# A change to a kernel

A Trainium2 kernel in Tile. Each change is traced through the code before it is run; then its result is given, and at the end why.

## The inputs

From the reference program:

~~~python
D_MODEL = 1024
BATCH = 1
SEQ = 1024
DEPTH = 2
N_MIXERS = 2
N_CONV_LAYERS = (DEPTH + 1) // 2
N_ATTN_LAYERS = DEPTH // 2
WIDTH = D_MODEL
N_PROJ = 4
CONV_K = 3
N_DIFF_HEADS = 8
HEAD_DIM = 64
V_DIM = 2 * HEAD_DIM
N_MAPS = 2 * N_DIFF_HEADS
NUM_BUCKETS = 32
MAX_EXACT = NUM_BUCKETS // 2
REL_MAX_DIST = 128
Q_BLOCK = 128
RMS_EPS = 1e-6
kernel_name = "hybrid_shortconv_diffattn_trunk"
_drawn_inputs = setup_inputs
def setup_inputs(seed: int = 0) -> dict:
    key = jax.random.key(seed)
    ks = jax.random.split(key, 13)
    f32 = jnp.float32
    x = jax.random.normal(ks[0], (BATCH, SEQ, D_MODEL), f32)
    norm_g = 1.0 + 0.02 * jax.random.normal(ks[1], (DEPTH, D_MODEL), f32)
    w_in = jax.random.normal(ks[2], (DEPTH, D_MODEL, N_PROJ * WIDTH), f32) * D_MODEL ** -0.5
    w_out = jax.random.normal(ks[3], (DEPTH, WIDTH, D_MODEL), f32) * WIDTH ** -0.5
    conv_w = jax.random.normal(ks[4], (N_CONV_LAYERS, WIDTH, CONV_K), f32) * CONV_K ** -0.5
    lambda_q1 = 0.1 * jax.random.normal(ks[5], (N_ATTN_LAYERS, HEAD_DIM), f32)
    lambda_k1 = 0.1 * jax.random.normal(ks[6], (N_ATTN_LAYERS, HEAD_DIM), f32)
    lambda_q2 = 0.1 * jax.random.normal(ks[7], (N_ATTN_LAYERS, HEAD_DIM), f32)
    lambda_k2 = 0.1 * jax.random.normal(ks[8], (N_ATTN_LAYERS, HEAD_DIM), f32)
    subln_g = 1.0 + 0.02 * jax.random.normal(ks[9], (N_ATTN_LAYERS, V_DIM), f32)
    rel_bias = 0.5 * jax.random.normal(ks[10], (NUM_BUCKETS, N_MAPS), f32)
    final_g = 1.0 + 0.02 * jax.random.normal(ks[11], (D_MODEL,), f32)
    return {"x": x, "norm_g": norm_g, "w_in": w_in, "w_out": w_out, "conv_w": conv_w,
            "lambda_q1": lambda_q1, "lambda_k1": lambda_k1, "lambda_q2": lambda_q2,
            "lambda_k2": lambda_k2, "subln_g": subln_g, "rel_bias": rel_bias,
            "final_g": final_g}
def setup_inputs(seed=0):
    import zlib
    import numpy as np
    out = dict(_drawn_inputs(seed))
    spreads = {}
    factors = {'lambda_q1': 64.0,
     'lambda_q2': 3.051,
     'lambda_k2': 4.731,
     'subln_g': 21.768,
     'final_g': 8.003}
    for name, (base, spread) in spreads.items():
        noise = np.random.default_rng([zlib.crc32(name.encode()), seed]).standard_normal(out[name].shape)
        drawn = base * np.exp(spread * noise) if base else spread * noise
        out[name] = __import__('jax').numpy.asarray(drawn.astype(out[name].dtype))
    for name, factor in factors.items():
        out[name] = (out[name] * factor).astype(out[name].dtype)
    return out
~~~

## The kernel

This version passes the check below.

~~~python
import math
from contextlib import ExitStack
import numpy as np
import concourse.bass as bass
import concourse.tile as tile
from concourse import mybir
from concourse._compat import with_exitstack
from concourse.masks import make_identity
F32 = mybir.dt.float32
F32R = mybir.dt.float32r
F16 = mybir.dt.float16
BF16 = mybir.dt.bfloat16
I32 = mybir.dt.int32
AF = mybir.ActivationFunctionType
ALU = mybir.AluOpType
AX = mybir.AxisListType.X
PSUM = bass.MemoryType.PSUM
DRAM = bass.MemoryType.DRAM
P = 128
D = 1024
S = 1024
KC = D // P
NH = 8
HD = 64
NMAPS = 16
NBUCK = 32
EPS = 1e-6
LAM_INIT = 0.8 - 0.6 * math.exp(-0.3)
MASK = -3.0e38
STRIP = 384
class Ring:
    def __init__(self, pool, tags):
        self.pool, self.tags, self.n = pool, tags, 0
    def tile(self, shape, dtype, name):
        tag = self.tags[self.n % len(self.tags)]
        self.n += 1
        return self.pool.tile(shape, dtype, tag=tag, name=name)
@with_exitstack
def trunk(ctx: ExitStack, tc: tile.TileContext, a: dict, out: bass.AP):
    nc = tc.nc
    V, A, G, T = nc.vector, nc.scalar, nc.gpsimd, nc.tensor
    dma = nc.sync.dma_start
    def f(t):
        return t.bitcast(F32)
    const = ctx.enter_context(tc.tile_pool(name="const", bufs=1))
    xp = ctx.enter_context(tc.tile_pool(name="xp", bufs=KC))
    wp = ctx.enter_context(tc.tile_pool(name="wp", bufs=1))
    sl = ctx.enter_context(tc.tile_pool(name="sl", bufs=1))
    sm = ctx.enter_context(tc.tile_pool(name="sm", bufs=1))
    dram = ctx.enter_context(tc.tile_pool(name="dram", bufs=1, space=DRAM))
    psm = ctx.enter_context(tc.tile_pool(name="psm", bufs=3, space=PSUM))
    pss = ctx.enter_context(tc.tile_pool(name="pss", bufs=2, space=PSUM))
    psa = ctx.enter_context(tc.tile_pool(name="psa", bufs=1, space=PSUM))
    WARM = 10
    def ring(name, n):
        return Ring(sl, [f"{name}{i}" for i in range(n)])
    r_k, r_q, r_v, r_z = ring("k", 4), ring("q", 5), ring("v", 4), ring("z", 2)
    r_p1, r_p2, r_w = ring("pa", 5), ring("pb", 3), ring("w", 1)
    y_tags = r_k.tags + r_q.tags + r_v.tags + r_p2.tags
    free = r_z.tags + r_p1.tags + r_w.tags
    g_sb = const.tile([P, 2, KC], F32, name="g_sb")
    dma(out=g_sb, in_=a["norm_g"])
    ident = const.tile([P, P], F32, name="ident")
    ones_r = const.tile([P, P], F32R, name="ones_r")
    ones = f(ones_r)
    ones16 = const.tile([P, 1], BF16, name="ones16")
    neghalf = const.tile([P, KC], F32, name="neghalf")
    cw = const.tile([P, KC, 3], F32, name="cw")
    fg = const.tile([P, KC], F32, name="fg")
    gsub = const.tile([P, 1], F32, name="gsub")
    rcol = const.tile([P, KC], F32, name="rcol")
    r_bc = const.tile([P, S], F32, name="r_bc")
    def constants():
        make_identity(nc, ident)
        V.memset(neghalf, 1.0)
        V.tensor_copy(out=ones_r, in_=neghalf[:, 0:1].to_broadcast([P, P]))
        V.memset(ones16, 1.0)
        V.memset(neghalf, -0.5)
        dma(out=cw, in_=a["conv_w"])
        V.tensor_scalar(out=cw, in0=cw, scalar1=0.5, scalar2=None, op0=ALU.mult)
        dma(out=fg, in_=a["final_g"])
        dma(out=gsub, in_=a["subln_g"])
        V.tensor_scalar(out=gsub, in0=gsub, scalar1=0.5 * (1.0 - LAM_INIT), scalar2=None, op0=ALU.mult)
    zero = sl.tile([P, 512], F16, tag=free[0], name="zero")
    V.memset(zero, 0.0)
    warm = psa.tile([P, 512], F32, tag="av", name="warm")
    for i in range(WARM):
        T.matmul(warm, lhsT=zero[:, :P], rhs=zero, start=True, stop=True)
    def unit(src, dst=None, raw=None, gain=None):
        wr = wp.tile([P, D], F32, tag="wr", bufs=1, name="wr") if raw is None else raw
        dma(out=wr, in_=src)
        wh, wl = dst or [wp.tile([P, D], F32R, tag=t, bufs=2, name=t) for t in ("wh", "wl")]
        with tc.high_priority():
            if gain is None:
                A.activation(out=wh, in_=wr, func=AF.Copy)
                G.tensor_tensor(out=wl, in0=wr, in1=f(wh), op=ALU.subtract)
            else:
                A.activation(out=wh, in_=wr, func=AF.Copy, scale=gain)
                V.scalar_tensor_tensor(out=wl, in0=wr, scalar=gain, in1=f(wh), op0=ALU.mult, op1=ALU.subtract)
        return wh, wl
    def mm3(ps, wh, wl, rh, rl, ranges, ks=range(KC)):
        for k in ks:
            s = slice(k * P, (k + 1) * P)
            for w, r in ((wh, rh), (wh, rl), (wl, rh)):
                for o, t, n in ranges:
                    T.matmul(ps[:, o:o + n], lhsT=w[:, s], rhs=r[k][:, t:t + n],
                             start=(k == 0 and r is rh and w is wh), stop=(k == KC - 1 and w is wl))
    HALF = (slice(0, 512), slice(512, 1024))
    FULL = ((0, 0, 512), (512, 512, 512))
    def new_x():
        xh = [xp.tile([P, S], F32R, tag="xh", name=f"xh{k}") for k in range(KC)]
        xl = [xp.tile([P, S], F32R, tag="xl", name=f"xl{k}") for k in range(KC)]
        return xh, xl
    def bf16_parts(sq, r1, r2, engs):
        def upper(t):
            return t.bitcast(BF16).rearrange("p (n two) -> p n two", two=2)[:, :, 1]
        engs[0].tensor_tensor(out=r1, in0=sq, in1=upper(sq), op=ALU.subtract)
        engs[1].tensor_tensor(out=r2, in0=r1, in1=upper(r1), op=ALU.subtract)
        return upper(sq), upper(r1), r2
    def col_sums(parts, n):
        cps = psa.tile([P, 512], F32, tag="av", name="cps")
        one = ones[:, 0:1] if parts[0].dtype == F32 else ones16
        for b in range(n):
            for i, part in enumerate(parts):
                T.matmul(cps[:, b:b + 1], lhsT=part[:, b * P:(b + 1) * P], rhs=one,
                         start=(i == 0), stop=(i == len(parts) - 1))
        return cps[:, :n]
    def norm_cols(sqs, n, rdst, tmp=None):
        if tmp:
            for sq in sqs[1:]:
                V.tensor_tensor(out=sqs[0], in0=sqs[0], in1=sq, op=ALU.add)
            sqs = bf16_parts(sqs[0], *tmp, (V, V))
        cps = col_sums(sqs, n)
        ms = const.tile([P, KC], F32, tag="ms", bufs=1, name="ms")
        V.tensor_scalar(out=ms[:, :n], in0=cps, scalar1=1.0 / D, scalar2=EPS, op0=ALU.mult, op1=ALU.add)
        G.tensor_tensor(out=rdst, in0=ms[:, :n], in1=neghalf[:, :n], op=ALU.pow)
    def spread(r, tiles, eng):
        n = r.shape[-1]
        rh = const.tile([P, 2, 4], F32R, tag="rh", bufs=2, name="rh")
        rh, rl = rh[:, 0, :n], rh[:, 1, :n]
        eng.tensor_copy(out=rh, in_=r)
        eng.tensor_tensor(out=rl, in0=r, in1=f(rh), op=ALU.subtract)
        for src, dg in zip((rh, rl), tiles):
            eng.tensor_tensor(out=dg, in0=ident.unsqueeze(1).to_broadcast([P, n, P]),
                              in1=f(src).unsqueeze(2).to_broadcast([P, n, P]), op=ALU.mult)
    def rows(tiles, n, at=None):
        pool, tag = at or (psa, "av")
        bps = pool.tile([P, 512], F32, tag=tag, name="bps")
        for i, dg in enumerate(tiles):
            T.matmul(bps[:, :n * P], lhsT=ones_r, rhs=dg.rearrange("p a b -> p (a b)"), start=(i == 0), stop=(i == 1))
        return bps[:, :n * P]
    def norm_rows(rsrc, dst, n, tags):
        for b0 in range(0, n, 4):
            nb = min(4, n - b0)
            dgs = sl.tile([P, 2, nb, P], F32R, tag=tags[b0 // 4 % len(tags)], name="dg")
            dgs = dgs[:, 0], dgs[:, 1]
            spread(rsrc[:, b0:b0 + nb], dgs, V)
            bps = rows(dgs, nb, (psm, "mm") if b0 else None)
            if dst is not None:
                A.activation(out=dst[:, b0 * P:(b0 + nb) * P], in_=bps, func=AF.Copy)
        return bps
    x2d = dram.tile([KC, P, S], F32, name="x2d")
    rrd = dram.tile([NH, 2, 512], F32, name="rrd")
    yd = dram.tile([NH, 2, P, 512], F32, name="yd")
    stripd = dram.tile([NMAPS, STRIP], F32, name="stripd")
    t_r2, t_acc, t_sq, t_v, t_xr, t_t = free[0], free[1], free[2], free[3], free[4:6], free[6:8]
    r_xr, r_t = Ring(sl, t_xr), Ring(sl, t_t)
    xh, xl = new_x()
    w3 = [(sl.tile([P, D], F32R, tag=y_tags[7 + 3 * u], name="w3h"),
           sl.tile([P, D], F32R, tag=y_tags[8 + 3 * u], name="w3l"),
           sl.tile([P, D], F32, tag=y_tags[9 + 3 * u], name="w3r")) for u in range(3)]
    ps3 = [[(pss.tile([P, 1024], F32, tag="sc", name="big"), FULL)],
           [(pss.tile([P, 1024], F32, tag="sc", name="big"), FULL)],
           [(psm.tile([P, 512], F32, tag="mm", name="mm"), ((0, 0, 512),)),
            (psm.tile([P, 512], F32, tag="mm", name="mm"), ((0, 512, 512),))]]
    acc = sl.tile([P, S], F32, tag=t_acc, name="acc")
    xrs = {}
    def pieces(k):
        return HALF if k == 0 else (slice(0, S),)
    def load_x(k):
        xrs[k] = r_xr.tile([P, S], F32, name="xr")
        for s in pieces(k):
            dma(out=xrs[k][:, s], in_=a["xT"][k][:, s])
    def split_x(k):
        xr = xrs.pop(k)
        for s in pieces(k):
            V.tensor_scalar(out=xh[k][:, s], in0=xr[:, s], scalar1=g_sb[:, 0, k:k + 1], scalar2=None, op0=ALU.mult)
            V.scalar_tensor_tensor(out=xl[k][:, s], in0=xr[:, s], scalar=g_sb[:, 0, k:k + 1], in1=f(xh[k])[:, s],
                                   op0=ALU.mult, op1=ALU.subtract)
        if k == 0:
            A.activation(out=acc, in_=xr, func=AF.Square)
            return
        sq = sl.tile([P, S], F32, tag=t_sq, name="sq")
        A.activation(out=sq, in_=xr, func=AF.Square)
        G.tensor_tensor(out=acc, in0=acc, in1=sq, op=ALU.add)
    for k2 in range(0, KC, 2):
        s2 = slice(k2 * P, (k2 + 2) * P)
        for u, (wh, wl, wr) in enumerate(w3):
            dma(out=wr[:, s2], in_=a["w_in0"][u][:, s2])
            if u == 0:
                load_x(k2)
        load_x(k2 + 1)
        for u, (wh, wl, wr) in enumerate(w3):
            A.activation(out=wh[:, s2], in_=wr[:, s2], func=AF.Copy)
            G.tensor_tensor(out=wl[:, s2], in0=wr[:, s2], in1=f(wh)[:, s2], op=ALU.subtract)
        for k in (k2, k2 + 1):
            split_x(k)
            for (wh, wl, _), pts in zip(w3, ps3):
                for pt, rng in pts:
                    mm3(pt, wh, wl, xh, xl, rng, ks=(k,))
        if k2 == 0:
            constants()
    with tc.high_priority(offset=100):
        norm_cols([acc], KC, rcol, (r_xr.tile([P, S], F32, name="r1"), r_xr.tile([P, S], BF16, name="r2")))
        norm_rows(rcol, r_bc, KC, [t_acc, t_xr[0]])
    r2 = sl.tile([P, S], F32, tag=t_r2, name="r2")
    V.tensor_tensor(out=r2, in0=r_bc, in1=r_bc, op=ALU.mult)
    yh = [sl.tile([P, S], F32R, tag=y_tags[2 * k], name=f"yh{k}") for k in range(KC)]
    yl = [sl.tile([P, S], F32R, tag=y_tags[2 * k + 1], name=f"yl{k}") for k in range(KC)]
    for c in range(KC):
        ps = {}
        for gi, gname in enumerate("cuzb"):
            if c == 0 and gi < 3:
                ps[gname] = [pt[:, o:o + 512] for pt, rng in ps3[gi] for o, _, _ in rng]
            else:
                wh, wl = unit(a["w_in0"][4 * c + gi])
                pt = pss.tile([P, 1024], F32, tag="sc", name="big")
                mm3(pt, wh, wl, xh, xl, FULL)
                ps[gname] = [pt[:, s] for s in HALF]
            if gname == "c":
                crs = []
                for i, s in enumerate(HALF):
                    cr = sm.tile([P, 512], F32, tag="hi", bufs=2, name="cr")
                    if c == 0:
                        A.activation(out=cr, in_=ps["c"][i], func=AF.Copy)
                    else:
                        V.tensor_tensor(out=cr, in0=ps["c"][i], in1=r2[:, s], op=ALU.mult)
                    crs.append(cr)
            elif gname == "u":
                v = sl.tile([P, S], F32, tag=t_v, name="v")
                for i, s in enumerate(HALF):
                    V.tensor_tensor(out=v[:, s], in0=ps["u"][i], in1=crs[i], op=ALU.mult)
                if c == 0:
                    V.tensor_tensor(out=v, in0=v, in1=r2, op=ALU.mult)
                t = r_t.tile([P, S], F32, name="t")
                G.tensor_scalar(out=t, in0=v, scalar1=cw[:, c, 2:3], scalar2=0.0, op0=ALU.mult, op1=ALU.add)
                for j in (1, 2):
                    V.scalar_tensor_tensor(out=t[:, j:], in0=v[:, :S - j], scalar=cw[:, c, 2 - j:3 - j],
                                           in1=t[:, j:], op0=ALU.mult, op1=ALU.add)
            elif gname == "z":
                zs = []
                for i, s in enumerate(HALF):
                    zr = sm.tile([P, 512], F32, tag="lo", bufs=2, name="zr")
                    V.tensor_tensor(out=zr, in0=ps["z"][i], in1=r_bc[:, s], op=ALU.mult)
                    th = sm.tile([P, 512], F32, tag=("dgh", "dgl")[i], name="th")
                    A.activation(out=th, in_=zr, func=AF.Tanh, scale=0.5)
                    V.scalar_tensor_tensor(out=th, in0=th, scalar=1.0, in1=zr, op0=ALU.add, op1=ALU.mult)
                    G.tensor_tensor(out=th, in0=th, in1=r_bc[:, s], op=ALU.mult)
                    zs.append(th)
                for i, s in enumerate(HALF):
                    G.tensor_tensor(out=t[:, s], in0=t[:, s], in1=zs[i], op=ALU.mult)
            else:
                for i, s in enumerate(HALF):
                    V.tensor_tensor(out=t[:, s], in0=ps["b"][i], in1=t[:, s], op=ALU.mult)
                A.activation(out=yh[c], in_=t, func=AF.Copy)
                V.tensor_tensor(out=yl[c], in0=t, in1=f(yh[c]), op=ALU.subtract)
    rb = sl.tile([NBUCK, NMAPS], F32, tag=t_r2, name="rb")
    dma(out=rb, in_=a["rel_bias"])
    oh = sl.tile([NBUCK, 256], F32, tag=t_sq, name="oh")
    dma(out=oh, in_=a["onehot"])
    bias_ps = psa.tile([P, 512], F32, tag="av", name="bias_ps")
    T.matmul(bias_ps[:NMAPS, :256], lhsT=rb, rhs=oh, start=True, stop=True)
    strip = sl.tile([NMAPS, STRIP], F32, tag=t_v, name="strip")
    V.memset(strip[:, :P - 1], MASK)
    V.tensor_copy(out=strip[:, P - 1:P + 255], in_=bias_ps[:NMAPS, :256])
    V.memset(strip[:, P + 255:], 0.0)
    dma(out=stripd, in_=strip)
    lq = sl.tile([P, 4, HD], F32, tag=t_r2, name="lq")
    dma(out=lq, in_=a["lam"].unsqueeze(0).partition_broadcast(P))
    lp = sl.tile([P, 2, HD], F32, tag=t_v, name="lp")
    V.tensor_tensor(out=lp, in0=lq[:, 0:4:2, :], in1=lq[:, 1:4:2, :], op=ALU.mult)
    ls = const.tile([P, 2], F32, name="ls")
    V.reduce_sum(out=ls, in_=lp, axis=AX)
    le = const.tile([P, 2], F32, name="le")
    A.activation(out=le, in_=ls, func=AF.Exp)
    lam = const.tile([P, 1], F32, name="lam")
    V.tensor_tensor(out=lam, in0=le[:, 0:1], in1=le[:, 1:2], op=ALU.subtract)
    V.tensor_scalar(out=lam, in0=lam, scalar1=LAM_INIT, scalar2=None, op0=ALU.add)
    lab = const.tile([P, 1], F32, name="lab")
    V.scalar_tensor_tensor(out=lab, in0=lam, scalar=-1.0, in1=lam, op0=ALU.mult, op1=ALU.max)
    V.tensor_scalar(out=lab, in0=lab, scalar1=1.0, scalar2=None, op0=ALU.add)
    V.reciprocal(out=lab, in_=lab)
    cc = const.tile([P, 1], F32, name="cc")
    V.tensor_scalar(out=cc, in0=lab, scalar1=2.0 ** 14, scalar2=None, op0=ALU.mult)
    nlam = const.tile([P, 1], F32, name="nlam")
    V.tensor_scalar(out=nlam, in0=lam, scalar1=-1.0, scalar2=None, op0=ALU.mult)
    ec2 = const.tile([P, 1], F32, name="ec2")
    V.tensor_scalar(out=ec2, in0=cc, scalar1=cc, scalar2=EPS, op0=ALU.mult, op1=ALU.mult)
    V.tensor_scalar(out=ec2, in0=ec2, scalar1=1e-37, scalar2=None, op0=ALU.max)
    xh, xl = new_x()
    acc = sl.tile([P, S], F32, tag=t_acc, name="acc")
    for d in range(KC):
        wh, wl = unit(a["w_out0"][d])
        xr = r_xr.tile([P, S], F32, name="xr")
        dma(out=xr, in_=a["xT"][d])
        pt = pss.tile([P, 1024], F32, tag="sc", name="big")
        mm3(pt, wh, wl, yh, yl, FULL)
        x2 = r_t.tile([P, S], F32, name="x2")
        V.tensor_tensor(out=x2, in0=pt, in1=xr, op=ALU.add)
        A.activation(out=xh[d], in_=x2, func=AF.Copy, scale=g_sb[:, 1, d:d + 1])
        V.scalar_tensor_tensor(out=xl[d], in0=x2, scalar=g_sb[:, 1, d:d + 1], in1=f(xh[d]),
                               op0=ALU.mult, op1=ALU.subtract)
        dma(out=x2d[d], in_=x2)
        if d == 0:
            A.activation(out=acc, in_=x2, func=AF.Square)
        else:
            sq = sl.tile([P, S], F32, tag=t_sq, name="sq")
            A.activation(out=sq, in_=x2, func=AF.Square)
            if d < KC - 1:
                G.tensor_tensor(out=acc, in0=acc, in1=sq, op=ALU.add)
    def input_norm():
        norm_cols([acc, sq], KC, rcol, (r_xr.tile([P, S], F32, name="r1"), r_xr.tile([P, S], BF16, name="r2")))
        norm_rows(rcol, r_bc, KC, [t_acc, t_xr[0]])
    heads = [dict() for _ in range(NH)]
    def proj(src, halves=(0, 1)):
        wh, wl = unit(src)
        for half in halves:
            s = HALF[half]
            pt = psm.tile([P, 512], F32, tag="mm", name="mm")
            mm3(pt, wh, wl, xh, xl, ((0, s.start, 512),))
            yield half, s, pt
    def proj_z(h, keep=None):
        for half, s, pt in proj(a["w_in1"][2 * NH + h]):
            with tc.high_priority():
                zr = sm.tile([P, 512], F32, tag="tq", name="zr")
                V.tensor_tensor(out=zr, in0=pt, in1=r_bc[:, s], op=ALU.mult)
            th = sm.tile([P, 512], F32, tag="hi", bufs=2, name="th") if keep is None else keep[:, s]
            A.activation(out=th, in_=zr, func=AF.Tanh, scale=0.5)
            V.scalar_tensor_tensor(out=th, in0=th, scalar=1.0, in1=zr, op0=ALU.add, op1=ALU.mult)
            if keep is None:
                o = heads[h]["o"]
                G.tensor_tensor(out=o[:, s], in0=o[:, s], in1=th, op=ALU.mult)
                dma(out=yd[h, half], in_=o[:, s])
    def proj_qk(h, kind, norm=None):
        own = (slice(0, HD), slice(HD, P))
        heads[h][kind] = tiles = {}
        if kind == "k":
            for m in range(2):
                tiles[m] = r_k.tile([P, S], F32R, name="kt")
        for half, s, pt in proj(a["w_in1"][(NH if kind == "k" else 0) + h], dict.fromkeys(g // 2 for g in order(h))):
            if norm and half == 0:
                norm()
            if kind == "q":
                for m in range(2):
                    tiles[m, half] = r_q.tile([P, 2, 512], F32R, name="qt")
            with tc.high_priority():
                tq = sm.tile([P, 512], F32, tag="tq", name="tq")
                if kind == "k":
                    V.scalar_tensor_tensor(out=tq, in0=pt, scalar=HD ** -0.5, in1=r_bc[:, s],
                                           op0=ALU.mult, op1=ALU.mult)
                    lo = sm.tile([P, 512], F32R, tag="lo", bufs=2, name="lo")
                    for m in range(2):
                        A.activation(out=tiles[m][own[m], s], in_=tq[own[m]], func=AF.Copy)
                        (G, V)[m].tensor_tensor(out=lo[own[m]], in0=tq[own[m]], in1=f(tiles[m])[own[m], s], op=ALU.subtract)
                        dma(out=f(tiles[m])[own[1 - m], s], in_=f(lo)[own[m]])
                else:
                    V.tensor_tensor(out=tq, in0=pt, in1=r_bc[:, s], op=ALU.mult)
                    for m in range(2):
                        qt = tiles[m, half]
                        A.activation(out=qt[own[m], 0, :], in_=tq[own[m]], func=AF.Copy)
                        G.tensor_tensor(out=qt[own[m], 1, :], in0=tq[own[m]], in1=f(qt)[own[m], 0, :], op=ALU.subtract)
                        dma(out=f(qt)[own[1 - m], ::-1, :], in_=f(qt)[own[m]])
    def proj_v(j, halves=range(4)):
        ws = [unit(a["w_v"][j, i]) for i in range(2)]
        if 0 in halves:
            vh, vl = (r_v.tile([P, KC, 256], F16, name="vt") for part in range(2))
            aux = r_w.tile([P, 4, 256], F32, name="aux")
            sq = sm.tile([P, 256], F32R, tag="sqw", name="sq")
            for k in range(KC):
                A.activation(out=aux[:, k % 4, :], in_=f(ws[k // 4][0])[:, (k % 4) * 256:(k % 4 + 1) * 256],
                             func=AF.Square, scale=g_sb[:, 1, k:k + 1])
                if k:
                    V.tensor_tensor(out=sq if k == KC - 1 else aux[:, k % 4, :], in0=aux[:, (k - 1) % 4, :],
                                    in1=aux[:, k % 4, :], op=ALU.add)
            nps = psa.tile([P, 512], F32, tag="av", name="nps")
            T.matmul(nps[:, :256], lhsT=ones_r, rhs=sq, start=True, stop=True)
            srow = aux[:, 0, :]
            half = aux[:, 1, :].bitcast(I32)
            V.tensor_scalar(out=half, in0=nps[:, :256].bitcast(I32), scalar1=24, scalar2=None, op0=ALU.logical_shift_right)
            V.tensor_scalar(out=half, in0=half, scalar1=-1, scalar2=199, op0=ALU.mult, op1=ALU.add)
            V.tensor_scalar(out=srow.bitcast(I32), in0=half, scalar1=23, scalar2=None, op0=ALU.logical_shift_left)
            sd = aux[:, 2, :].rearrange("p (a b) -> p a b", b=P)
            G.tensor_tensor(out=sd, in0=srow.rearrange("p (a b) -> p a b", b=P),
                            in1=ident.unsqueeze(1).to_broadcast([P, 2, P]), op=ALU.mult)
            us = sm.tile([P, 2], F32, tag="us", bufs=2, name="us")
            V.reduce_sum(out=us, in_=sd, axis=AX)
            V.reciprocal(out=us, in_=us)
            for h in (2 * j, 2 * j + 1):
                heads[h]["v"] = vh, vl, us[:, h % 2:h % 2 + 1], srow
        vh, vl, _, srow = heads[2 * j]["v"]
        for tp in halves:
            pt = psm.tile([P, 2, 256], F32, tag="mm", name="mm")
            for i in range(2):
                ts = slice((2 * tp + i) * P, (2 * tp + i + 1) * P)
                for k in range(KC):
                    wh, wl = ws[k // 4]
                    kk = slice((k % 4) * 256, (k % 4 + 1) * 256)
                    T.matmul(pt[:, i, :], lhsT=xh[k][:, ts], rhs=wh[:, kk], start=(k == 0), stop=False)
                    T.matmul(pt[:, i, :], lhsT=xh[k][:, ts], rhs=wl[:, kk], start=False, stop=False)
                    T.matmul(pt[:, i, :], lhsT=xl[k][:, ts], rhs=wh[:, kk], start=False, stop=(k == KC - 1))
            bs = slice(2 * tp, 2 * tp + 2)
            with tc.high_priority():
                tv = sm.tile([P, 2, 256], F32, tag="tq", name="tv")
                for i in range(2):
                    V.scalar_tensor_tensor(out=tv[:, i, :], in0=pt[:, i, :], scalar=rcol[:, 2 * tp + i:2 * tp + i + 1],
                                           in1=srow, op0=ALU.mult, op1=ALU.mult)
                A.activation(out=vh[:, bs, :], in_=tv, func=AF.Copy)
                G.tensor_tensor(out=vl[:, bs, :], in0=tv, in1=vh[:, bs, :], op=ALU.subtract)
    def scores(h, g, qi):
        hd = heads[h]
        qb = 2 * g + qi
        L = (qb + 1) * P
        n = max(256, L)
        st = sm.tile([P, 2], F32, tag="st", bufs=4, name="st")
        p1_ = r_p1.tile([P, S], F32, name="p1")
        p2_ = r_p2.tile([P, S], F32, name="p2")
        near = slice(max(0, L - 256), L)
        nw = min(256, L)
        off = 128 if qb == 4 else 0
        for maps in ((0, 1),) if n <= 512 else ((0,), (1,)):
            sc = pss.tile([P, len(maps), 1024 // len(maps)], F32, tag="sc", name="sc")[:, :, off:]
            for i, m in enumerate(maps):
                qt = hd["q"][m, g // 2]
                kt = hd["k"][m]
                ts = slice((qb % 4) * P, (qb % 4 + 1) * P)
                cuts = sorted({0, min(n, 512 - off), n})
                for c0, c1_ in zip(cuts, cuts[1:]):
                    for var in range(2):
                        T.matmul(sc[:, i, c0:c1_], lhsT=qt[:, var, ts], rhs=kt[:, c0:c1_],
                                 start=(var == 0), stop=(var == 1))
            ms = slice(maps[0], maps[-1] + 1)
            V.tensor_tensor(out=sc[:, :, near], in0=sc[:, :, near], in1=hd["bias"][:, ms, nw - 1::-1], op=ALU.add)
            nm = sm.tile([P, 2], F32, tag="nm", bufs=4, name="nm")
            V.tensor_reduce(out=nm[:, ms], in_=sc[:, :, :L], axis=AX, op=ALU.max, negate=True)
            for i, m in enumerate(maps):
                A.activation(out=(p1_, p2_)[m][:, :L], in_=sc[:, i, :L], func=AF.Exp, bias=nm[:, m:m + 1],
                             accum_out=st[:, m:m + 1])
        cs = sm.tile([P, 2], F32, tag="cs", bufs=2, name="cs")
        V.reciprocal(out=cs, in_=st)
        V.tensor_scalar(out=cs[:, 1:2], in0=cs[:, 1:2], scalar1=st[:, 0:1], scalar2=nlam, op0=ALU.mult, op1=ALU.mult)
        V.tensor_scalar(out=cs[:, 0:1], in0=cs[:, 0:1], scalar1=cc, scalar2=None, op0=ALU.mult)
        V.scalar_tensor_tensor(out=p1_[:, :L], in0=p2_[:, :L], scalar=cs[:, 1:2], in1=p1_[:, :L],
                               op0=ALU.mult, op1=ALU.add)
        p16 = p2_.bitcast(F16)
        ah, al = p16[:, :L], p16[:, L:2 * L]
        if qb >= 5:
            A.activation(out=p1_[:, :L], in_=p1_[:, :L], func=AF.Copy, scale=cs[:, 0:1])
            A.activation(out=ah, in_=p1_[:, :L], func=AF.Copy)
            G.tensor_tensor(out=al, in0=p1_[:, :L], in1=ah, op=ALU.subtract)
        else:
            A.activation(out=ah, in_=p1_[:, :L], func=AF.Copy, scale=cs[:, 0:1])
            V.scalar_tensor_tensor(out=al, in0=p1_[:, :L], scalar=cs[:, 0:1], in1=ah, op0=ALU.mult, op1=ALU.subtract)
        at = p1_.bitcast(F16).rearrange("p (b q) -> p b q", q=P)
        dma(out=at[:, :2 * qb + 2, :], in_=p16[:, :2 * L], transpose=True)
        hd["at", qb] = at
    def values(h, g):
        hd = heads[h]
        es = slice((h % 2) * P, (h % 2 + 1) * P)
        vh, vl, us, _ = hd["v"]
        av = psa.tile([P, 512], F32, tag="av", name="av")
        for qi in range(2):
            qb = 2 * g + qi
            at = hd["at", qb]
            for kb in range(qb + 1):
                for v, r in ((vh, kb), (vh, qb + 1 + kb), (vl, kb)):
                    T.matmul(av[:, qi * P:(qi + 1) * P], lhsT=v[:, kb, es], rhs=at[:, r, :],
                             start=(kb == 0 and r == 0 and v is vh), stop=(kb == qb and v is vl))
        if "o" not in hd:
            hd["o"] = r_z.tile([P, S], F32, name="o")
        with tc.high_priority():
            V.tensor_scalar(out=hd["o"][:, g * 256:(g + 1) * 256], in0=av[:, :256], scalar1=us, scalar2=None, op0=ALU.mult)
    def head_norm(h, half):
        o = heads[h]["o"][:, HALF[half]]
        sq = sm.tile([P, 512], F32, tag="dgh", name="sqo")
        A.activation(out=sq, in_=o, func=AF.Square)
        parts = bf16_parts(sq, sm.tile([P, 512], F32, tag="dgl", name="r1"),
                           sm.tile([P, 512], BF16, tag="r2", name="r2"), (G, G))
        cps = col_sums(parts, 4)
        rr = sm.tile([P, 4], F32, tag="rr", bufs=2, name="rr")
        V.tensor_scalar(out=rr, in0=cps, scalar1=1.0 / P, scalar2=ec2, op0=ALU.mult, op1=ALU.add)
        G.tensor_tensor(out=rr, in0=rr, in1=neghalf[:, 0:4], op=ALU.pow)
        with nc.allow_non_contiguous_dma(reason="512 single elements"):
            dma(out=rrd[h, half].rearrange("(b p) -> p b", p=P), in_=rr)
        rb = sm.tile([P, 512], F32, tag="dgh", name="rb")
        dma(out=rb, in_=rrd[h, half].unsqueeze(0).partition_broadcast(P))
        yield
        G.tensor_tensor(out=o, in0=o, in1=rb, op=ALU.mult)
        yield
    norms = []
    def attention(h):
        heads[h]["bias"] = bias = sm.tile([P, 2, 256], F32, tag="bias", bufs=2, name="bias")
        src = stripd[2 * h:2 * h + 1, :]
        dma(out=bias, in_=bass.AP(src.tensor, src.offset, [[1, P], [STRIP, 2], [1, 256]]))
        for i, g in enumerate(order(h)):
            for qi in range(2):
                scores(h, g, qi)
            values(h, g)
            if i % 2 == 0 and norms:
                next(norms.pop())
            if i % 2:
                norms.append(head_norm(h, g // 2))
                next(norms[-1])
    AHEAD = 4000
    def order(h):
        return (3, 2, 1, 0) if h in DESC else (0, 1, 2, 3)
    DESC = (1, 3)
    proj_qk(0, "k", input_norm)
    proj_qk(0, "q")
    proj_v(0)
    for h in range(NH):
        with tc.high_priority(offset=AHEAD):
            attention(h)
        if h + 1 < NH:
            proj_qk(h + 1, "k")
            proj_qk(h + 1, "q")
        if h > 0:
            proj_z(h - 1)
        if h + 2 - h % 2 < NH:
            proj_v(h // 2 + 1, (2 * (h % 2), 2 * (h % 2) + 1))
    L7 = NH - 1
    next(norms.pop())
    sz7 = r_k.tile([P, S], F32, name="sz7")
    proj_z(L7, sz7)
    o7 = heads[L7]["o"]
    yh, yl = new_x()
    r_yr = Ring(sl, [r_k.tags[1], r_q.tags[r_q.n % 5]])
    def split_y(h, half, yr):
        s = HALF[half]
        A.activation(out=yh[h][:, s], in_=yr, func=AF.Copy)
        (G, V)[h % 2].tensor_tensor(out=yl[h][:, s], in0=yr, in1=f(yh[h])[:, s], op=ALU.subtract)
    def fetch_y(half, r_yr):
        s = HALF[half]
        for h in range(L7):
            if h % 2 == 0:
                yr2 = r_yr.tile([P, 2, 512], F32, name="yr")
            dma(out=yr2[:, h % 2, :], in_=yd[h, half])
            split_y(h, half, yr2[:, h % 2, :])
        V.tensor_tensor(out=o7[:, s], in0=o7[:, s], in1=sz7[:, s], op=ALU.mult)
        split_y(L7, half, o7[:, s])
    def out_part(t0, n, x3s):
        ts = slice(t0, t0 + n)
        acc = sm.tile([P, n], F32, tag="tq", name="acc") if n == 512 else sm.tile([P, n], F32, tag="bias", bufs=2, name="acc")
        for d in range(KC):
            wh, wl = out_unit(d)
            xr = sm.tile([P, n], F32, tag="hi", bufs=2, name="xr")
            dma(out=xr, in_=x2d[d][:, ts])
            pt = psm.tile([P, 512], F32, tag="mm", name="mm")
            mm3(pt, wh, wl, yh, yl, ((0, t0, n),))
            x3 = x3s[d // 2][:, d % 2, :]
            with tc.high_priority():
                V.tensor_tensor(out=x3, in0=pt[:, :n], in1=xr, op=ALU.add)
            if d == 0:
                A.activation(out=acc, in_=x3, func=AF.Square)
            else:
                sq = sm.tile([P, n], F32, tag="dgh", name="sq")
                A.activation(out=sq, in_=x3, func=AF.Square)
                if d < KC - 1:
                    G.tensor_tensor(out=acc, in0=acc, in1=sq, op=ALU.add)
            A.activation(out=x3, in_=x3, func=AF.Copy, scale=fg[:, d:d + 1])
        return acc, sq
    def finish(t0, n, x3s, accs):
        nb = n // P
        rc = const.tile([P, 4], F32, tag="rc", bufs=2, name="rc")
        tmp = None if t0 + n == S else (sm.tile([P, n], F32, tag="dgl", name="r1"), sm.tile([P, n], BF16, tag="r2", name="r2"))
        norm_cols(accs, nb, rc[:, :nb], tmp)
        rt = None if t0 + n == S else r_bc[:, t0:t0 + n]
        rps = norm_rows(rc, rt, nb, r_p1.tags[:1])
        for d in range(0, KC, 2):
            pair = x3s[d // 2]
            eng, r = (V, rps[:, :n]) if rt is None else (G, rt)
            eng.tensor_tensor(out=pair, in0=pair, in1=r.unsqueeze(1).to_broadcast([P, 2, n]), op=ALU.mult)
            dma(out=out[d:d + 2, :, t0:t0 + n].rearrange("d p t -> p d t"), in_=pair)
    def x3_tiles(tags, n):
        tiles = [sl.tile([P, 1024 // n, n], F32, tag=tag, name="x3") for tag in tags]
        return [t[:, i:i + 2, :] for t in tiles for i in range(0, 1024 // n, 2)]
    fetch_y(0, r_yr)
    q7 = [r_q.tags[(r_q.n + 1 + i) % 5] for i in range(4)]
    wtags = [None] * 4 + r_v.tags[:2] + q7 + r_k.tags[2:] + r_w.tags + r_p2.tags
    wo = []
    def out_unit(d):
        if d == len(wo):
            dst = None if d < 2 else [sl.tile([P, D], F32R, tag=t, name="wo") for t in wtags[2 * d:2 * d + 2]]
            raw = r_yr.tile([P, D], F32, name="wr") if d % 2 else None
            wo.append(unit(a["w_out1"][d], dst, raw, gsub))
        return wo[d]
    x3a = x3_tiles(r_v.tags[2:] + r_z.tags[:1] + r_p1.tags[1:2], 512)
    accs = out_part(0, 512, x3a)
    fetch_y(1, r_yr)
    finish(0, 512, x3a, accs)
    for t0, tags in ((512, r_p1.tags[2:4]), (768, [r_p1.tags[4]] + r_z.tags[1:])):
        x3b = x3_tiles(tags, 256)
        finish(t0, 256, x3b, out_part(t0, 256, x3b))
def _onehot():
    d = np.arange(256)
    large = 16 + (np.log(np.maximum(d, 1).astype(np.float32) / np.float32(16))
                  / np.float32(math.log(8.0)) * np.float32(16)).astype(np.int32)
    b = np.where(d < 16, d, np.minimum(large, NBUCK - 1))
    m = np.zeros((NBUCK, 256), np.float32)
    m[b, np.arange(256)] += 1.0
    m[NBUCK - 1] -= 1.0
    return m
def _layout(i):
    c = np.ascontiguousarray
    w_in, w_out = np.asarray(i["w_in"]), np.asarray(i["w_out"])
    w0 = w_in[0].reshape(KC, P, 4, KC, P)[:, :, [1, 2, 3, 0]]
    w1 = w_in[1].reshape(KC, P, 4, KC, P)
    ar = {
        "xT": c(np.asarray(i["x"])[0].T).reshape(KC, P, S),
        "w_in0": c(w0.transpose(3, 2, 1, 0, 4)).reshape(32, P, D),
        "w_in1": c(w1[:, :, [0, 1, 3]].transpose(2, 3, 1, 0, 4)).reshape(24, P, D),
        "w_v": c(w_in[1][:, 2 * D:3 * D].reshape(2, 4, P, 4, 256).transpose(3, 0, 2, 1, 4)).reshape(4, 2, P, D),
        "w_out0": c(w_out[0].reshape(KC, P, KC, P).transpose(2, 1, 0, 3)).reshape(KC, P, D),
        "w_out1": c(w_out[1].reshape(KC, P, KC, P).transpose(2, 1, 0, 3)).reshape(KC, P, D),
        "norm_g": c(np.asarray(i["norm_g"]).reshape(2, KC, P).transpose(2, 0, 1)),
        "final_g": c(np.asarray(i["final_g"]).reshape(KC, P).T),
        "conv_w": c(np.asarray(i["conv_w"])[0].reshape(KC, P, 3).transpose(1, 0, 2)),
        "subln_g": c(np.asarray(i["subln_g"])[0].reshape(P, 1)),
        "rel_bias": c(np.asarray(i["rel_bias"])),
        "lam": c(np.stack([np.asarray(i[n])[0] for n in ("lambda_q1", "lambda_k1", "lambda_q2", "lambda_k2")])),
        "onehot": _onehot(),
    }
    return ar
def kernel(**inputs):
    import concourse.bacc as bacc
    from concourse.bass_utils import run_bass_kernel_spmd as run
    nc = bacc.Bacc("TRN2", target_bir_lowering=False, num_devices=1)
    arrays, aps = {}, {}
    for name, arr in _layout(inputs).items():
        arrays[f"in_{name}"] = arr
        aps[name] = nc.dram_tensor(f"in_{name}", arr.shape, mybir.dt.from_np(arr.dtype), kind="ExternalInput").ap()
    out = nc.dram_tensor("out_T", (KC, P, S), F32, kind="ExternalOutput").ap()
    with tile.TileContext(nc, schedule_with_timeline_sim=True) as tc:
        trunk(tc, aps, out)
    r = run(nc, [arrays], core_ids=[0])
    got = np.asarray(r.results[0]["out_T"]).reshape(D, S)
    return np.ascontiguousarray(got.T).reshape(1, S, D)
~~~

## The check

Each version is built for the chip and then run in the instruction-level simulator with its race detector on. The run must end, and the outputs must be finite and agree with the reference within bounds. A version can fail by a data race, a semaphore race, a deadlock, NaN or inf, wrong values, a read of memory that it has not written, or a refusal by the build. The simulator fills memory that was never written with NaN and refuses most reads of bytes that still belong to an earlier tile. Tile gives a tile its slot at its first write; tiles of one tag take their slots in the order in which the code first writes them, while other ready work may be reordered; a deadlock over slots is found when the kernel is built. The race detector takes semaphore waits and drains, with what follows from them, as order. Queue order serves between TensorE's matmuls and transposes, except in the row-tile case below; on another engine it does not order a compute instruction's write after an earlier compute instruction's read, whatever the distance. It also counts as data races, when nothing orders them, two engines on one PSUM bank and 32-partition quadrant, reads included; two matmuls from different row tiles of one tiling mode into one bank and quadrant; and two Pool instructions in which different Q7 cores both read or both write the same 16 partitions, the cores being counted from each operand's start partition. A wait on an engine's compute instruction covers its earlier compute instructions. Most reads of SBUF or PSUM bytes last written under another tensor's name are refused, padding included.

## Change 1, to the kernel above

~~~diff
--- before.py
+++ after.py
@@ -341,15 +341,16 @@
                 o = heads[h]["o"]
                 G.tensor_tensor(out=o[:, s], in0=o[:, s], in1=th, op=ALU.mult)
                 dma(out=yd[h, half], in_=o[:, s])
-    def proj_qk(h, kind, norm=None):
+            yield
+    def proj_qk(h, kind, norm=False):
         own = (slice(0, HD), slice(HD, P))
         heads[h][kind] = tiles = {}
         if kind == "k":
             for m in range(2):
                 tiles[m] = r_k.tile([P, S], F32R, name="kt")
-        for half, s, pt in proj(a["w_in1"][(NH if kind == "k" else 0) + h], dict.fromkeys(g // 2 for g in order(h))):
+        for half, s, pt in proj(a["w_in1"][(NH if kind == "k" else 0) + h], (0, 1)):
             if norm and half == 0:
-                norm()
+                yield
             if kind == "q":
                 for m in range(2):
                     tiles[m, half] = r_q.tile([P, 2, 512], F32R, name="qt")
@@ -370,6 +371,7 @@
                         A.activation(out=qt[own[m], 0, :], in_=tq[own[m]], func=AF.Copy)
                         G.tensor_tensor(out=qt[own[m], 1, :], in0=tq[own[m]], in1=f(qt)[own[m], 0, :], op=ALU.subtract)
                         dma(out=f(qt)[own[1 - m], ::-1, :], in_=f(qt)[own[m]])
+            yield
     def proj_v(j, halves=range(4)):
         ws = [unit(a["w_v"][j, i]) for i in range(2)]
         if 0 in halves:
@@ -485,6 +487,7 @@
         A.activation(out=sq, in_=o, func=AF.Square)
         parts = bf16_parts(sq, sm.tile([P, 512], F32, tag="dgl", name="r1"),
                            sm.tile([P, 512], BF16, tag="r2", name="r2"), (G, G))
+        yield
         cps = col_sums(parts, 4)
         rr = sm.tile([P, 4], F32, tag="rr", bufs=2, name="rr")
         V.tensor_scalar(out=rr, in0=cps, scalar1=1.0 / P, scalar2=ec2, op0=ALU.mult, op1=ALU.add)
@@ -493,47 +496,46 @@
             dma(out=rrd[h, half].rearrange("(b p) -> p b", p=P), in_=rr)
         rb = sm.tile([P, 512], F32, tag="dgh", name="rb")
         dma(out=rb, in_=rrd[h, half].unsqueeze(0).partition_broadcast(P))
-        yield
         G.tensor_tensor(out=o, in0=o, in1=rb, op=ALU.mult)
         yield
-    norms = []
-    def attention(h):
+    def bias_of(h):
         heads[h]["bias"] = bias = sm.tile([P, 2, 256], F32, tag="bias", bufs=2, name="bias")
         src = stripd[2 * h:2 * h + 1, :]
         dma(out=bias, in_=bass.AP(src.tensor, src.offset, [[1, P], [STRIP, 2], [1, 256]]))
-        for i, g in enumerate(order(h)):
-            for qi in range(2):
-                scores(h, g, qi)
-            values(h, g)
-            if i % 2 == 0 and norms:
-                next(norms.pop())
-            if i % 2:
-                norms.append(head_norm(h, g // 2))
-                next(norms[-1])
-    AHEAD = 4000
-    def order(h):
-        return (3, 2, 1, 0) if h in DESC else (0, 1, 2, 3)
-    DESC = (1, 3)
-    proj_qk(0, "k", input_norm)
-    proj_qk(0, "q")
-    proj_v(0)
-    for h in range(NH):
-        with tc.high_priority(offset=AHEAD):
-            attention(h)
-        if h + 1 < NH:
-            proj_qk(h + 1, "k")
-            proj_qk(h + 1, "q")
-        if h > 0:
-            proj_z(h - 1)
-        if h + 2 - h % 2 < NH:
-            proj_v(h // 2 + 1, (2 * (h % 2), 2 * (h % 2) + 1))
     L7 = NH - 1
-    next(norms.pop())
-    sz7 = r_k.tile([P, S], F32, name="sz7")
-    proj_z(L7, sz7)
-    o7 = heads[L7]["o"]
-    yh, yl = new_x()
-    r_yr = Ring(sl, [r_k.tags[1], r_q.tags[r_q.n % 5]])
+    blocks = [(h, qb) for h in range(L7 - 1) for qb in range(8)]
+    blocks += [(h, 4 * half + i) for half in range(2) for h in (L7 - 1, L7) for i in range(4)]
+    LAG = 3
+    kq = {(h, kind): proj_qk(h, kind, norm=h == 0) for h in range(NH) for kind in "kq"}
+    zg = {h: proj_z(h) for h in range(L7)}
+    def gate7():
+        sz7.append(r_k.tile([P, S], F32, name="sz7"))
+        yield from proj_z(L7, sz7[0])
+    sz7 = []
+    zg[L7] = gate7()
+    def k(h):
+        next(kq[h, "k"])
+    def q(h):
+        next(kq[h, "q"])
+    def z(h):
+        next(zg[h])
+    def v(j, part):
+        proj_v(j, (2 * part, 2 * part + 1))
+    fill = {i: [] for i in range(8 * NH)}
+    for h in range(L7 - 1):
+        n = 8 * h
+        fill[n].append((q, h))
+        fill[n + 1].append((v, h // 2 + 1, h % 2))
+        for i, item in ((3, (k, h + 1)), (4, (q, h + 1)), (5, (k, h + 1))):
+            fill[n + i].append(item)
+        if h:
+            fill[n + 6].append((z, h - 1))
+            fill[n + 7].append((z, h - 1))
+    n = 8 * (L7 - 1)
+    for i, item in ((0, (k, L7)), (1, (q, L7)), (2, (z, L7 - 2)), (3, (k, L7)), (4, (q, L7 - 1)), (6, (z, L7 - 2)),
+                    (8, (q, L7)), (9, (z, L7 - 1)), (11, (z, L7)), (13, (z, L7 - 1)), (14, (z, L7))):
+        fill[n + i].append(item)
+    yh, yl, wo = [], [], []
     def split_y(h, half, yr):
         s = HALF[half]
         A.activation(out=yh[h][:, s], in_=yr, func=AF.Copy)
@@ -545,13 +547,14 @@
                 yr2 = r_yr.tile([P, 2, 512], F32, name="yr")
             dma(out=yr2[:, h % 2, :], in_=yd[h, half])
             split_y(h, half, yr2[:, h % 2, :])
-        V.tensor_tensor(out=o7[:, s], in0=o7[:, s], in1=sz7[:, s], op=ALU.mult)
+        o7 = heads[L7]["o"]
+        V.tensor_tensor(out=o7[:, s], in0=o7[:, s], in1=sz7[0][:, s], op=ALU.mult)
         split_y(L7, half, o7[:, s])
-    def out_part(t0, n, x3s):
+    def out_part(t0, n, x3s, wtags=None, r_yr=None):
         ts = slice(t0, t0 + n)
         acc = sm.tile([P, n], F32, tag="tq", name="acc") if n == 512 else sm.tile([P, n], F32, tag="bias", bufs=2, name="acc")
         for d in range(KC):
-            wh, wl = out_unit(d)
+            wh, wl = out_unit(d, wtags, r_yr)
             xr = sm.tile([P, n], F32, tag="hi", bufs=2, name="xr")
             dma(out=xr, in_=x2d[d][:, ts])
             pt = psm.tile([P, 512], F32, tag="mm", name="mm")
@@ -559,6 +562,7 @@
             x3 = x3s[d // 2][:, d % 2, :]
             with tc.high_priority():
                 V.tensor_tensor(out=x3, in0=pt[:, :n], in1=xr, op=ALU.add)
+            sq = None
             if d == 0:
                 A.activation(out=acc, in_=x3, func=AF.Square)
             else:
@@ -567,7 +571,7 @@
                 if d < KC - 1:
                     G.tensor_tensor(out=acc, in0=acc, in1=sq, op=ALU.add)
             A.activation(out=x3, in_=x3, func=AF.Copy, scale=fg[:, d:d + 1])
-        return acc, sq
+            yield acc, sq
     def finish(t0, n, x3s, accs):
         nb = n // P
         rc = const.tile([P, 4], F32, tag="rc", bufs=2, name="rc")
@@ -583,23 +587,63 @@
     def x3_tiles(tags, n):
         tiles = [sl.tile([P, 1024 // n, n], F32, tag=tag, name="x3") for tag in tags]
         return [t[:, i:i + 2, :] for t in tiles for i in range(0, 1024 // n, 2)]
-    fetch_y(0, r_yr)
-    q7 = [r_q.tags[(r_q.n + 1 + i) % 5] for i in range(4)]
-    wtags = [None] * 4 + r_v.tags[:2] + q7 + r_k.tags[2:] + r_w.tags + r_p2.tags
-    wo = []
-    def out_unit(d):
+    def out_unit(d, wtags, r_yr):
         if d == len(wo):
             dst = None if d < 2 else [sl.tile([P, D], F32R, tag=t, name="wo") for t in wtags[2 * d:2 * d + 2]]
             raw = r_yr.tile([P, D], F32, name="wr") if d % 2 else None
             wo.append(unit(a["w_out1"][d], dst, raw, gsub))
         return wo[d]
-    x3a = x3_tiles(r_v.tags[2:] + r_z.tags[:1] + r_p1.tags[1:2], 512)
-    accs = out_part(0, 512, x3a)
-    fetch_y(1, r_yr)
-    finish(0, 512, x3a, accs)
-    for t0, tags in ((512, r_p1.tags[2:4]), (768, [r_p1.tags[4]] + r_z.tags[1:])):
-        x3b = x3_tiles(tags, 256)
-        finish(t0, 256, x3b, out_part(t0, 256, x3b))
+    def layer1():
+        ahead = kq[0, "k"], kq[0, "q"]
+        for it in ahead:
+            next(it)
+        input_norm()
+        for it in ahead:
+            next(it)
+        next(kq[0, "k"])
+        proj_v(0, range(4))
+        norms = []
+        for i, (h, qb) in enumerate(blocks):
+            if "bias" not in heads[h]:
+                bias_of(h)
+            scores(h, qb // 2, qb % 2)
+            for it in norms:
+                next(it)
+            norms = []
+            for fn, *args in fill[i]:
+                fn(*args)
+            if i >= LAG and (i - LAG) % 2:
+                ph, pqb = blocks[i - LAG]
+                values(ph, pqb // 2)
+                if pqb % 4 == 3:
+                    norms.append(head_norm(ph, pqb // 4))
+                    next(norms[-1])
+        r_yr = Ring(sl, [r_k.tags[1], r_q.tags[r_q.n % 5]])
+        q7 = [r_q.tags[(r_q.n + 1 + i) % 5] for i in range(4)]
+        wtags = [None] * 4 + r_v.tags[:2] + q7 + r_k.tags[2:] + r_z.tags[:1] + r_p2.tags
+        yh[:], yl[:] = new_x()
+        fetch_y(0, r_yr)
+        x3a = x3_tiles(r_p1.tags[4:] + r_w.tags + r_v.tags[2:], 512)
+        for d, accs in enumerate(out_part(0, 512, x3a, wtags, r_yr)):
+            for it in norms:
+                next(it)
+            norms = []
+            if d in (0, 3):
+                values(L7, 2 + d // 3)
+            if d == 3:
+                norms.append(head_norm(L7, 1))
+                next(norms[0])
+        fetch_y(1, r_yr)
+        done = [(0, 512, x3a, accs)]
+        for t0, tags in ((512, r_p1.tags[2:4]), (768, r_p1.tags[1:2] + r_z.tags[1:])):
+            x3b = x3_tiles(tags, 256)
+            for d, accs in enumerate(out_part(t0, 256, x3b)):
+                if d == 2:
+                    finish(*done.pop())
+            done.append((t0, 256, x3b, accs))
+        finish(*done.pop())
+    with tc.manual_schedule(engines={mybir.EngineType.PE}):
+        layer1()
 def _onehot():
     d = np.arange(256)
     large = 16 + (np.log(np.maximum(d, 1).astype(np.float32) / np.float32(16))
~~~

### Trace

1. The diff in order.
 - `proj_z` gains a `yield` after each half and becomes a generator. It touches `tq`, `hi`, `mm` and `yd`.
 - `proj_qk` takes a flag `norm`, uses halves `(0, 1)`, yields before half 0's evacuation when `norm` is set, and yields after each half. It touches `kt`, `qt`, `mm`, and `wh`/`wl` through `unit`.
 - `head_norm` yields before `col_sums` and no longer yields between the `rb` load and the multiply. Tags are `dgh`, `dgl`, `r2`, `rr` and psa `av`.
 - `attention` becomes `bias_of`, `blocks`, `fill` and `LAG = 3`, with generator tables `kq` and `zg`. `order`, `DESC` and `AHEAD` go.
 - `sz7` and `o7` are reached later, and `yh`, `yl`, `wo` start as empty lists.
 - `out_part` becomes a generator, and `out_unit` takes its tags.
 - `layer1` orders everything, under `tc.manual_schedule(engines={mybir.EngineType.PE})`.

2. `proj_qk` as a generator, for h = 0. `proj` runs `wh, wl = unit(src)` once, before its loop over halves, so one weight pair serves both halves and stays live until half 1's `mm3`. With `norm` true, the first `next` traces the unit and half 0's matmuls and stops at the bare `yield`. The second `next` does half 0's evacuation and stops at the trailing `yield`. The third does half 1. Each generator therefore needs three calls.

3. The prologue of `layer1`, counted.
 - First loop: k0 and q0 get one `next` each. Weight pairs 1 (k0) and 2 (q0) are allocated, and two `mm` tiles are held.
 - `input_norm()`: `rows` for b0 = 0 uses `av`, and for b0 = 4 it uses `(psm, "mm")`, the third of `bufs=3`. The question whether psm runs out here closes, because the two held `pt` tiles and this one make three.
 - Second loop: k0 and q0 get their second `next`, so both `pt` tiles are evacuated using the fresh `r_bc`.
 - `next(kq[0, "k"])`: k0 half 1, after which pair 1 has no later reader.
 - `proj_v(0, range(4))`.
 - q0 has had two calls. Its third comes from `fill[n].append((q, h))` with h = 0, n = 0, run in block 0 after `scores`. No other entry names q0, since `n + 4` names `(q, h + 1)`. Q0's half 1 therefore lies after `proj_v(0)` in the code.

4. Does `proj_v(0)` find two weight slots? Its first line is `ws = [unit(a["w_v"][j, i]) for i in range(2)]`, and `unit` without `dst` allocates `wp.tile([P, D], F32R, tag=t, bufs=2, name=t)` for `wh` and `wl`. Two slots exist per tag. At that point:
 - Pair 1 (k0) is finished with, so ws[0] can take its slot.
 - Pair 2 (q0) still has a reader: the `mm3` of q0's half 1, traced later in block 0.
 - ws[1] needs pair 2's slot, because ws[0] is held by the same `proj_v` calls that use ws[1]: for k from 4 to 7 the matmuls read `ws[k // 4]`, that is ws[1], into the same accumulation group as k from 0 to 3.
 The first write of ws[1], `A.activation(out=wh, in_=wr, func=AF.Copy)`, thus waits for q0's half 1.

5. Can q0's half 1 run ahead of `proj_v(0)` and free the slot? Two facts bear on it.
 - PE order: `layer1()` runs under `manual_schedule` for PE. If this keeps PE in traced order, the matmul into `nps` precedes q0's half 1. It reads `sq`, which sums squares over all k, ws[1] included. That matmul waits for ws[1], ws[1] waits for q0's half 1, and q0's half 1 stands behind the matmul.
 - Tag order, independent of what `manual_schedule` does: q0's half 1 writes `psm.tile(..., tag="mm")`. In the code, `proj_v(0, range(4))` allocates four `mm` tiles before it, one per `tp`, and tiles of one tag are first written in code order. psm has 3 buffers. Tiles tp = 0, 1 and 2 can be opened with ws[0] alone, but tp = 3 needs a release. Release of tp = 0 needs its k = 4..7 matmuls and the `tv` evacuation that reads `srow`, and both need ws[1]. The fifth `mm` tile, q0's half 1, cannot be first written before the fourth.
 The cycle is: ws[1] → q0 half 1's read of pair 2 → fifth `mm` tile → fourth `mm` tile → finish of tp = 0 → ws[1]. No line breaks it, and it holds on every schedule.

6. Does the steady state show the same excess?
 - For h = 1: fill 11 opens k2, fill 12 opens q2, fill 13 finishes k2, fills 14 and 15 run z0 in k2's slot, and fill 16 finishes q2. Fill 17 then runs v with both slots free. At most two pairs are live.
 - In the tail, n = 48: k7 half 0 opens at 48, and q7 half 0 at 49 is a new pair.
 - The tail's entry for q6 half 1 is at 52, while z5 opens at 50. Q6 opened at fill 44 and is still held, and k7 closes only at 51.
 - At 48, q6 plus k7 make two pairs, and q7 at 49 would be a third, with k7 half 1 due at 51 and q6 half 1 at 52. A second slot cycle of the same kind appears likely here. Step 5 meets its cycle first.

7. The remaining places, briefly.
 - `head_norm`: `next(norms[-1])` creates the parts, and the next block finishes with `col_sums` and the multiply. `rb` takes `dgh` after `sqo`, whose last readers are the column-sum matmuls traced before it. It closes.
 - `values`: `(i - LAG) % 2` picks odd qb for i = 4, 6, ..., 62. The last is block 59, (6, 7). L7's groups 2 and 3 follow at `d in (0, 3)` of `out_part`, before `fetch_y(1, ...)`. Coverage is complete.
 - `out_part` yields `(acc, sq)`, with `sq` None at d = 0. `finish` uses only the last tuple, where `sq` is set.

8. Weighing. No race or unwritten read was found in the traced places. The certain fault is in the prologue: three weight pairs must be live at once in two `wh`/`wl` slots, and q0's second half cannot move ahead of `proj_v(0)`. The forecast is a deadlock over slots, found when the kernel is built, before any value is computed.

Verdict before the run: it deadlocks (chance of passing: 4 in 100).

### Result

The version deadlocked.

~~~text
DeadlockException: Deadlock detected!
Tile bias_4564 (needed by I-4565, InstDMACopy from kernel.py::504) is waiting for a slot of tag 'bias' (without tag= or offset=, a tile's tag is its name) of pool 'sm' (bufs=2); all of that tag's slots are held by bias_3282, bias_3848.
Tile wr_3361 (needed by I-3362, InstDMACopy from kernel.py::91) is waiting for a slot of tag 'wr' (without tag= or offset=, a tile's tag is its name) of pool 'wp' (bufs=1); all of that tag's slots are held by wr_3032.
Tile wh_3034 (needed by I-3036, InstActivation from kernel.py::95) is waiting for a slot of tag 'wh' (without tag= or offset=, a tile's tag is its name) of pool 'wp' (bufs=2); all of that tag's slots are held by wh_2891, wh_3028.
If the tiles on a line above must be live at the same time, raise bufs= for their tag or give some of them another tag.
  line 686, in kernel: with tile.TileContext(nc, schedule_with_timeline_sim=True) as tc:
~~~

## Trying a fix

Step 5 found it: likely wh_3034 is ws[1], wh_3028 ws[0], wh_2891 q0's pair; the wr and bias waits queue behind. Loading weights per half cures this and step 6's tail. Separately, z6's second half, fill 61, precedes values(6, 3) at 62 and its norm at 63.

~~~diff
--- before.py
+++ after.py
@@ -324,6 +324,6 @@
     heads = [dict() for _ in range(NH)]
     def proj(src, halves=(0, 1)):
-        wh, wl = unit(src)
         for half in halves:
+            wh, wl = unit(src)
             s = HALF[half]
             pt = psm.tile([P, 512], F32, tag="mm", name="mm")
@@ -534,5 +534,5 @@
     n = 8 * (L7 - 1)
     for i, item in ((0, (k, L7)), (1, (q, L7)), (2, (z, L7 - 2)), (3, (k, L7)), (4, (q, L7 - 1)), (6, (z, L7 - 2)),
-                    (8, (q, L7)), (9, (z, L7 - 1)), (11, (z, L7)), (13, (z, L7 - 1)), (14, (z, L7))):
+                    (8, (q, L7)), (9, (z, L7 - 1)), (11, (z, L7)), (14, (z, L7)), (15, (z, L7 - 1))):
         fill[n + i].append(item)
     yh, yl, wo = [], [], []
~~~

No projection keeps weights across a yield, so `proj_v` finds both slots; the tail's four open generators hold none. At block 63 the norm of head 6 finishes before `fill` gates it, and `fetch_y(1, ...)` follows. No SBUF is added, though each projection loads its weights twice. `proj_v(2)` at 17 waits for `values(1, 3)` at 18, but needs no third `mm` tile meanwhile. An untraced slot order in the tail is the remaining risk. Chance of passing: 80 in 100.

The patched version passed the check.

The run confirms that the two edits together remove the deadlock and pass the check; the patched version was not run on a chip. Neither edit was tested alone, so the fault over z6's second half rests on the recount. The patch cures both and keeps the interleaving. It costs one more weight load per projection: each `proj` now loads its pair again for the second half.

## Why change 1 failed

The case turns on the two slots per weight tag (`bufs=2`): a pair is released only after its last reader, and that reader must not depend, through data, slots or a kept engine order, on anything that waits for the slot. A wait that is traced before the reader is harmless where the reader can pass it, as with `proj_v(2)` at 17 and `values(1, 3)` at 18. Before the change, `proj_qk(0, "q")` ran both halves before `proj_v(0)`.

The second fault is one of code order: a read traced before the write of its bytes cannot wait for that write. Before the change, `proj_z(h - 1)` followed the whole of `attention(h)`, so `o` was complete.

On a chip. The build stops while the instructions are being ordered, so no program exists and nothing reaches a chip.

The trace in hindsight. Step 4 decided it, with step 3's count of calls; step 5 closed the cycle. No `mm` tile is among the waiters that the message names, so the PE arm of step 5, at the `nps` matmul, is likely where the build stopped.

Step 6's tail cycle recounts correctly: q6, k7 and q7 would hold three pairs at 49, and z5 would ask for a fourth at 50. It was not run by itself. The patched version removes it, since no pair outlives its half.

Step 7 checked which blocks `values` covers, but not whether every reader of `o` comes after them. It missed z6's half 1 at fill 61: the gate reads columns 512 to 1023 of `o`, while columns 768 to 1023 are written only at i = 62. That order was not run without the cycle; the patched version moves the entry to 63.

To carry over. When straight code becomes generators interleaved by a table, count for every point how many tiles of a tag, here the weight pairs, are still to be read against the slots of that tag, the prologue included. Where they exceed the slots, check that the reader that frees a slot does not depend on what waits for it. Check also that each table entry comes after the step that writes what it reads.
